# A change to a kernel

A Trainium2 kernel in raw Bass. Each change is traced through the code before it is run; then its result is given, and at the end why.

## The inputs

From the reference program:

~~~python
D_MODEL = 1024
BATCH = 1
SEQ = 1024
DEPTH = 2
DEC_BATCH = 8
DEC_SEQ = 1
PAST_LEN = 8192
PAGE_SIZE = 128
N_MIXERS = 2
N_DN_LAYERS = (DEPTH + 1) // 2
N_S5_LAYERS = DEPTH // 2
DN_QK_HEADS = 8
DN_V_HEADS = 16
DN_HEAD_K = 128
DN_HEAD_V = 128
DN_KEY_DIM = DN_QK_HEADS * DN_HEAD_K
DN_VAL_DIM = DN_V_HEADS * DN_HEAD_V
DN_CONV_DIM = 2 * DN_KEY_DIM + DN_VAL_DIM
DN_CONV_W = 4
DN_CHUNK = 64
DN_IN_DIM = DN_CONV_DIM + DN_VAL_DIM + 2 * DN_V_HEADS
S5_GROUP = 16
S5_GROUPS = D_MODEL // S5_GROUP
S5_STATE = 64
FFN_HIDDEN = -(-(8 * D_MODEL) // (3 * 256)) * 256
EPS = 1e-6
kernel_name = 'hybrid_gdn_s5_decoder_step'
~~~

The reference program's inputs, by name, type and shape:

~~~text
x_prompt: float32 [1, 1024, 1024]
x_sample: float32 [8, 1, 1024]
state_dn_ssm: float32 [1, 8, 16, 128, 128]
state_dn_conv: float32 [1, 8, 3, 4096]
state_s5_re: float32 [1, 8, 64, 64]
state_s5_im: float32 [1, 8, 64, 64]
norm_mix_g: float32 [2, 1024]
norm_ffn_g: float32 [2, 1024]
final_norm_g: float32 [1024]
w_dn_in: float32 [1, 1024, 6176]
dn_conv_w: float32 [1, 4, 4096]
dn_a_log: float32 [1, 16]
dn_dt_bias: float32 [1, 16]
dn_norm_g: float32 [1, 128]
w_dn_out: float32 [1, 2048, 1024]
s5_a_re: float32 [1, 64, 64]
s5_a_im: float32 [1, 64, 64]
s5_log_dt: float32 [1, 64]
s5_b_re: float32 [1, 64, 64, 16]
s5_b_im: float32 [1, 64, 64, 16]
s5_c_re: float32 [1, 64, 16, 64]
s5_c_im: float32 [1, 64, 16, 64]
s5_d: float32 [1, 1024]
w_s5_glu: float32 [1, 1024, 2048]
w_ffn_in: float32 [2, 1024, 5632]
w_ffn_out: float32 [2, 2816, 1024]
~~~

## The kernel

This version passes the check below. Parts that the changes do not touch are left out, as marked.

~~~python
import math
from contextlib import ExitStack
import itertools
import numpy as np
import concourse.bass as bass
from concourse import mybir
F32 = mybir.dt.float32
F32R = mybir.dt.float32r
ALU = mybir.AluOpType
AF = mybir.ActivationFunctionType
P = 128
D = 1024
KT = D // P
T = 1024
# ... lines 15 to 18 left out
HQK, HV = 8, 16
CONVW = 4
# ... lines 21 to 25 left out
QCH = 2
NQ = T // CH // QCH
# ... lines 28 to 38 left out
def build(nc, dr, plan):
    ctx = ExitStack()
    with ctx:
# ... lines 42 to 53 left out
        ident = sb("ident", [P, P])
        gains = sb("gains", [P, 5, KT])
        ps = ctx.enter_context(nc.psum_tensor("ps", [P, 8, 512], F32))
# ... lines 57 to 59 left out
        lev_done = sem("lev_done")
        const_ready = sem("const_ready")
# ... lines 62 to 85 left out
        sems = {"PE": sem("pe_steps"), "ACT": sem("act_steps"), "DVE": sem("dve_steps"), "POOL": sem("pool_steps")}
        class Eng:
# ... lines 88 to 92 left out
            def go(self, ins, *names):
                ins.then_inc(sems[self.who], 1)
                self.n += 1
                for name in names:
                    if name is not None:
                        plan[(self.who, self.pfx + name)] = self.n
                return ins
            def until(self, who, value):
                if value > self.seen.get(who, 0):
                    self.e.wait_ge(sems[who], value)
                    self.seen[who] = value
            def after(self, who, name):
                value = plan.get((who, self.pfx + name))
                if value is None:
                    plan["missing"].add((who, self.pfx + name))
                    value = 1
                self.until(who, value)
# ... lines 110 to 120 left out
            def bank(self, name):
                b = plan.get(("bank", self.pfx + name))
                if b is None:
                    plan["missing"].add(("bank", self.pfx + name))
                    b = 0
                return b
# ... lines 127 to 158 left out
        def blk(n):
            return slice(n * NB, (n + 1) * NB)
# ... lines 161 to 166 left out
        def project(p, u, bank, name, ready=None):
# ... lines 168 to 215 left out
        def norm_pe(p, banks=0):
# ... lines 217 to 239 left out
        def sums(p, n, bank, last=False):
# ... lines 241 to 275 left out
        def norm_blocks_dve(v, gi, ready=None):
# ... lines 277 to 282 left out
            for k in range(NC3 * KT + 2):
                n, kt = divmod(k, KT)
                if n < NC3:
# ... lines 286 to 288 left out
                    v.go(V.scalar_tensor_tensor(ring(nh, k), x[:, kt, blk(n)], gains[:, gi, kt:kt + 1], nr[:, blk(n)], ALU.mult, ALU.mult), f"h{n}.{kt}")
                if k >= 2:
                    n, kt = divmod(k - 2, KT)
                    v.after("ACT", f"hi{n}.{kt}")
                    v.go(V.tensor_tensor(hlo[:, kt, blk(n)], ring(nh, k - 2), hhi[:, kt, blk(n)].bitcast(F32), ALU.subtract), f"lo{n}.{kt}")
# ... lines 294 to 303 left out
        def m_(name, shape):
            mix[name] = sb(name, shape, F32, mixc)
            return mix[name]
# ... lines 307 to 313 stand in the diff
        drw = m_("drw", [P, B // 2, P])
        drt = drw[0:B, 0]
        S0 = m_("S0", [P, B, P])
        vnew = m_("vnew", [P, 2, P])
        S = m_("S", [P, 2, P])
        ohi = sb("ohi", [P, 2, N], F32R, mixc)
        olo = sb("olo", [P, 2, N], F32R, mixc)
        tabs = m_("tabs", [P, 6, KT, HV])
        stab = m_("stab", [P, 2, HV, B])
        tg = m_("tg", [P, 6, 2, KT])
        cw = m_("cw", [P, HQK, 4, CONVW])
        cst = m_("cst", [P, 4, 3, B])
        cso = m_("cso", [P, 4, 3, B])
# ... lines 327 to 334 stand in the diff
        nsq = qkv[:, 0:2]
        nr = zb[:, 1]
        nh = qkv[:, 2:4]
        ba = zb[:, 0]
        bst = dwork[:, 0:8].rearrange("p a b c -> p a (b c)")
        def pro_pe(p):
            p.e.wait_ge(const_ready, 1)
            def low_bank(who, name):
                plan[("bank", p.pfx + name)] = int(name[-1])
# ... lines 344 to 348 left out
            p.e.wait_ge(const_ready, 6)
            for c in range(KT):
                ins = nc.tensor.transpose(ps[:, 0, c * 32:(c + 1) * 32], ba[0:32, c * P:(c + 1) * P], ident[0:32, 0:32])
            ins = nc.tensor.transpose(ps[0:B, 1, 0:32], ba[0:32, T:N], ident[0:32, 0:32])
# ... lines 353 to 359 left out
        def pro_act(a):
            a.e.wait_ge(const_ready, 1)
# ... lines 362 to 382 left out
        def pro_dve(v):
# ... lines 384 to 386 left out
            nb_ = KT * HV
            v.e.wait_ge(in_par, 16 * 6)
            for t in range(2):
                src = ps[:, 0, 0:256].rearrange("p (c f) -> p c f", f=32)[:, :, 16 * t:16 * t + 16]
# ... lines 391 to 403 left out
            g3 = bst[:, 3, 0:nb_ + 16].rearrange("p (c h) -> p c h", h=HV)
            v.do(V.scalar_tensor_tensor(g3, g3, -1.0, bst[:, 5, 0:HV].unsqueeze(1).to_broadcast([P, KT + 1, HV]), ALU.mult, ALU.mult))
            flat = lambda a_: a_.rearrange("p c h -> p (c h)")
            gp = bst[:, 6, 256:384].rearrange("p (i q h c) -> p i q h c", i=HQK, q=NQ, h=2)
            g_ = bst[:, 3, 0:nb_].rearrange("p (q c i h) -> p i q h c", q=NQ, c=QCH, i=HQK)
            for c in range(QCH):
                for h in range(2):
                    v.go(V.tensor_copy(gp[:, :, :, h, c], g_[:, :, :, h, c]))
            v.do(V.tensor_scalar(flat(tabs[:, 0]), bst[:, 1, 0:nb_], -1.0, None, ALU.mult))
            for j, s_ in ((0, 3), (1, 1)):
                i0 = bst[0:B, s_, nb_:nb_ + 16].unsqueeze(2).to_broadcast([B, HV, B])
                i1 = ident[0:B, 0:B].unsqueeze(1).to_broadcast([B, HV, B])
                v.do(V.tensor_tensor(bst[0:B, 7, 128 * j:128 * j + 128].rearrange("p (h b) -> p h b", b=B), i0, i1, ALU.mult))
            v.do(V.tensor_copy(flat(tabs[:, 1]), bst[:, 3, 0:nb_]), "g")
            v.after("ACT", "dt")
            v.do(V.tensor_tensor(R(1), par[:, 0], R(0), ALU.mult))
            v.do(V.tensor_tensor(R(2), par[:, 1], R(0), ALU.mult), "rth")
# ... lines 421 to 427 stand in the diff
            r = 4 * (NQ * i + q)
            return keep_rows[t_, r:r + 4].rearrange("r n -> (r n)").unsqueeze(0).to_broadcast([P, 4 * P])
        def mix_rows(sp, i):
# ... lines 431 to 437 stand in the diff
                if i_ or q:
                    sp.after("PE", quad_ahead(i_, q) + f"o{QCH - 1}")
                sp.e.dma_start(f4(EG), row_of(1, i_, q)).then_inc(eg_in, 16)
            def delta_row(i_, h, k):
                n = 2 * i_ + h
                if k == 0:
                    sp.after("ACT", f"{i_}.drow{h}")
# ... lines 445 to 448 left out
                    if n:
                        sp.after("DVE", f"{i_}.snew0.1" if h else f"{i_ - 1}.snew1.1")
                else:
                    sp.after("DVE", f"{i_}.snew{h}.0")
                    sp.e.wait_ge(drw_in, 32 * n + 16)
                sp.e.dma_start(drw[:, :, :].rearrange("p b v -> p (b v)"), keep_del[4 * k:4 * k + 4].rearrange("b v -> (b v)").unsqueeze(0).to_broadcast([P, 4 * P])).then_inc(drw_in, 16)
# ... lines 455 to 458 left out
            else:
# ... lines 460 to 469 left out
                dec_row(i + 1, 0)
                eg_row(i, 3)
# ... lines 472 to 479 stand in the diff
        SAMPLE_QUAD = {0: 0, 2: 1}
        def f4(a_):
            return a_.rearrange("p a b -> p (a b)")
        def gate_cols(q):
            return slice(QCH * CH * q, QCH * CH * (q + 1)) if q < NQ else slice(T, N)
        def gate_buf(w):
            return gsq[:, :, 0:w] if w > B else gsq[:, :, QCH * CH:]
        def chunk(q, c):
            return slice((QCH * q + c) * CH, (QCH * q + c + 1) * CH)
        def quad_ahead(i, q):
            return f"{i}.{q - 1}." if q else f"{i - 1}.{NQ - 1}."
        def piece_at(q, s):
            if s not in PIECE_SLOTS[q]:
                return None
            k = sum(len(t) for t in PIECE_SLOTS[:q]) + PIECE_SLOTS[q].index(s)
            return k % KT, k // KT
# ... lines 496 to 502 stand in the diff
                held[b] = (who, name)
                plan[("bank", p.pfx + name)] = b
                return b
            def take(who, name):
                nonlocal dense
                dense += 1
                return use(DENSE[(dense - 1) % 7], who, name)
            def aside(who, name, free_at):
                b = min(free, key=lambda k: (free[k], k))
                free[b] = free_at
                return use(b, who, name)
            def dense_steps(i, t):
                u = unit("mix", i, t)
                s = wait_weights(p, u)
                for n in range(NC3):
                    b = take("ACT", f"{i}.cv{t}.{n}" if t < 4 else f"{i}.z{t - 4}.{n}")
# ... lines 519 to 531 left out
            def gate(g, w, bank=take):
                p.after("DVE", g + "osq")
                b = bank("ACT", g + "oln")
                p.go(nc.tensor.matmul(ps[:, b, 0:2 * w], ones[:, :], gate_buf(w), start=True, stop=True), g + "ones")
            def norm(i, j):
                p.after("DVE", f"{i}.sq{j}")
                for n in range(NC3):
                    b = take("ACT", f"{i}.ln{j}.{n}")
                    p.go(nc.tensor.matmul(ps[:, b, 0:NB], ones[:, :], sqr[j][:, blk(n)], start=True, stop=True), f"{i}.nk{j}.{n}")
            def gram(i, q, bank):
                g = f"{i}.{q}."
                p.after("DVE", f"{i}.qn1")
                b = bank("DVE", g + "NT")
                for t in range(2):
                    for c in range(QCH):
# ... lines 547 to 585 stand in the diff
            def out_piece(e, m, n, bank):
                u = unit("mix", e, 6 + m // 4)
                s = wait_weights(p, u)
                p.after("DVE", f"{e}.{n + 1}.olo")
                b = bank("DVE", f"{e}.x{m}.{n}")
                k = 0
                for kt in range(2):
                    c = kt * 512 + (m % 4) * P
                    for w, r in ((whi, ohi), (whi, olo), (wlo, ohi)):
                        ins = nc.tensor.matmul(ps[:, b, 0:NB], w[:, s, c:c + P], r[:, kt, blk(n)], start=k == 0, stop=k == 5)
# ... lines 596 to 599 left out
            def slot(i, q, s):
                g = f"{i}.{q}."
                h = SAMPLE_QUAD.get(q)
                now = (i * NQ + q) * SLOTS + s
                def until(d):
                    return lambda who, name: aside(who, name, now + d)
# ... lines 606 to 611 left out
                if s == 5 and h is not None:
# ... lines 613 to 616 left out
                    for n in range(B):
                        ins = nc.tensor.matmul(ps[:, b, 2 * n:2 * n + 2], S0[:, n], qkv[:, 0:2, T + n], start=True, stop=True)
# ... lines 619 to 621 left out
                if s == 7 and q + 1 < NQ:
                    gram(i, q + 1, until(1))
                if s == 10:
                    if q == 0:
                        p.after("ACT", f"{i}.silu3")
                    b = aside("ACT", g + "vb", now)
                    for j in range(4):
                        ins = nc.tensor.transpose(ps[:, b, j * P:(j + 1) * P], qkv[:, 2 + j // 2, chunk(q, j % 2)], ident[:, :])
                    p.go(ins, g + "vT")
                if s == 7 and h is not None:
                    p.after("DVE", f"{i}.delta{h}")
                    b = aside("ACT", f"{i}.drow{h}", now + 1)
                    p.go(nc.tensor.transpose(ps[0:B, b, 0:P], sdel[:, 1, h, :], ident[:, :]), f"{i}.drow{h}")
                if s == 11:
                    b = aside("DVE", g + "kd", now + 2)
                    for c in range(QCH):
# ... lines 638 to 693 stand in the diff
                    if i:
                        chain(e, NQ - 1, k)
                        if k == 0:
                            gate(f"{e}.{NQ - 2}.", QCH * CH)
                for k, _ in enumerate(dense_steps(i, 1)):
                    if i and k < 2:
                        chain(e, NQ - 1, 6 + k)
                    if i and k == 4:
                        gate(f"{e}.{NQ - 1}.", QCH * CH)
# ... lines 703 to 708 left out
                for _ in dense_steps(i, 4):
                    pass
# ... lines 711 to 719 stand in the diff
                chain(e, NQ - 1, k)
                out_piece(e, k, 0, take)
            gate(f"{e}.{NQ - 1}.", QCH * CH)
            for n in (1, 2):
                for m in range(KT):
                    out_piece(e, m, n, take)
        def mix_act(a):
            A = nc.scalar
            def evac(i, t):
                g = f"{i}."
                if t >= 2 and i:
# ... lines 731 to 742 stand in the diff
            def root(i, j):
                g = f"{i}."
                for n in range(NC3):
                    a.after("PE", g + f"nk{j}.{n}")
                    a.go(A.activation(sqr[j][:, blk(n)], ps[:, a.bank(g + f"ln{j}.{n}"), 0:NB], AF.Ln, bias=eps_t[:, 0:1]), g + f"ln{j}.{n}")
                a.after("ACT", g + f"ln{j}.{NC3 - 1}")
                a.go(A.activation(sqr[j], sqr[j], AF.Exp, scale=-0.5), g + f"nr{j}")
            def gate_r(g, w):
                a.after("PE", g + "ones")
                a.do(A.activation(gate_buf(w), ps[:, a.bank(g + "oln"), 0:2 * w].rearrange("p (h n) -> p h n", h=2), AF.Ln, bias=eps_t[:, 0:1], scale=1.0 / P), g + "oln")
                a.go(A.activation(gate_buf(w), gate_buf(w), AF.Exp, scale=-0.5), g + "or")
            def gate_hi(g, cols, free):
                if free is not None:
                    a.after("PE", free)
                a.after("DVE", g + "og")
                a.go(A.activation(ohi[:, :, cols], qkv[:, 2:4, cols], AF.Copy), g + "ohi")
            def decay(i, q):
                g = f"{i}.{q}."
                a.after("DVE", g + "diff")
                a.go(A.activation(f4(DEC[q % 2]), f4(DEC[q % 2]), AF.Exp), g + "expd")
# ... lines 763 to 769 stand in the diff
                cc = QCH * q + c
                if k % 4 == 1:
                    if c:
# ... lines 773 to 782 stand in the diff
                    chain(i, q - 1, CHAIN_SLOT[s])
                if s == 3 and q >= 2:
                    gate_r(f"{i}.{q - 2}.", QCH * CH)
# ... lines 786 to 813 left out
            def state_out(i):
                a.after("DVE", f"{i}.{NQ - 1}.S{QCH - 1}")
                A.dma_start(dr["sp"][i], S[:, :, :]).then_inc(out_sp, 16)
            A.dma_start(cst[:, :, :, :], dr["cin"][0]).then_inc(in_conv, 16)
            A.dma_start(S0[:, :, :], dr["sin"][0, :, 0:B]).then_inc(in_state, 16)
            for i in range(HQK):
# ... lines 820 to 849 left out
                for t in range(2):
                    for n in range(NC3):
                        a.after("PE", g + f"c{4 + t}.{n}")
                        a.go(A.activation(zb[:, t, blk(n)], ps[:, a.bank(g + f"z{t}.{n}"), 0:NB], AF.Silu), g + f"z{t}.{n}")
                        if t == 1 and n == 1:
                            first_t(i, 0)
                A.preload_act_table_set(LOGEXP)
                for q in range(NQ):
# ... lines 858 to 869 stand in the diff
            e = HQK - 1
            gate_r(f"{e}.{NQ - 2}.", QCH * CH)
# ... lines 872 to 876 left out
            gate_r(f"{e}.{NQ - 1}.", QCH * CH)
# ... lines 878 to 883 left out
        def mix_dve(v):
            V = nc.vector
# ... lines 886 to 892 stand in the diff
                    v.go(V.tensor_copy(tg[:, t_], src[:, i:i + 1].rearrange("p a h c -> p (a h) c")))
                v.do(V.tensor_copy(sdel[:, 4:6], stab[:, :, :, :].rearrange("p t (g h) b -> p t g h b", h=2)[:, :, i:i + 1].rearrange("p t a h b -> p t (a h) b")), f"{i}.tab")
            def conv(i, t):
                g = f"{i}."
                if t == 0:
                    v.e.wait_ge(in_conv, 16 * (i + 1))
# ... lines 899 to 905 stand in the diff
                    if j:
                        v.after("DVE", g + f"t{t}.{j - 1}")
                    v.go(V.scalar_tensor_tensor(o, pre[:, t % 2, j:j + T], w[:, j:j + 1], o, ALU.mult, ALU.add), g + f"t{t}.{j}")
# ... lines 909 to 911 left out
                v.go(V.tensor_copy(cpo[:, t], pre[:, t % 2, T:T + 3]))
                v.go(V.tensor_copy(cso[:, t, 0:2], cst[:, t, 1:3]))
                v.go(V.tensor_copy(cso[:, t, 2], pre[:, t % 2, 3 + T:3 + N]), g + f"conv{t}")
            def gate_sq(i, q):
                g = f"{i}.{q}."
                cols = gate_cols(q)
                if q < NQ:
                    v.after("ACT", g + f"o{QCH - 1}")
                else:
                    v.after("DVE", f"{i}.so1")
                v.go(V.tensor_tensor(gate_buf(cols.stop - cols.start), qkv[:, 2:4, cols], qkv[:, 2:4, cols], ALU.mult), g + "osq")
# ... lines 923 to 941 left out
            def pairs(ap):
                return ap.rearrange("p (c n) -> p c n", n=P)
            def decay(i, q):
                g = f"{i}.{q}."
                v.e.wait_ge(dec_in[q % 2], 16 * (NQ // 2 * i + q // 2 + 1))
                for j in range(4):
                    c = QCH * q + j % 2
                    M = DEC[q % 2][:, j]
                    v.go(V.scalar_tensor_tensor(M, M, tg[:, 5, j // 2, c:c + 1], incl[:, :], ALU.subtract, ALU.min), g + "diff")
            def triangle(i, q):
                g = f"{i}.{q}."
                v.after("PE", g + "G")
                v.after("ACT", g + "expd")
                if q >= 2:
                    v.after("PE", f"{i}.{q - 2}.o{QCH - 1}")
                b = v.bank(g + "NT")
                M = DEC[q % 2]
                for h in range(2):
                    v.go(V.tensor_tensor(ATT[q % 2][:, 2 * h:2 * h + 2], pairs(ps[:, b, 0:256]), M[:, 2 * h:2 * h + 2], ALU.mult), g + "ATT")
                v.after("DVE", g + "ATT")
# ... lines 962 to 974 stand in the diff
                for h in range(2):
                    v.go(V.tensor_tensor(EG[:, 2 * h:2 * h + 2], EG[:, 2 * h:2 * h + 2], pairs(qkv[:, 1, QCH * q * CH:QCH * (q + 1) * CH]), ALU.mult), g + "qg")
            def scale_k(i, q):
                g = f"{i}.{q}."
                v.after("PE", g + "kT")
                b = v.bank(g + "kd")
                for h in range(2):
                    v.go(V.tensor_tensor(KD[:, 2 * h:2 * h + 2], pairs(ps[:, b, 0:256]), tg[:, 3, h, QCH * q:QCH * (q + 1)].unsqueeze(2).to_broadcast([P, QCH, P]), ALU.mult), g + "kd")
# ... lines 983 to 992 stand in the diff
                cc = QCH * q + c
                if k % 4 == 0:
                    v.after("PE", g + f"kS{c}")
# ... lines 996 to 1006 stand in the diff
                v.go(V.tensor_tensor(x[:, m, blk(n)], ps[:, v.bank(f"{e}.x{m}.{n}"), 0:NB], x[:, m, blk(n)], ALU.add), f"{e}.x{m}.{n}")
            def sample_add(i, q, k):
# ... lines 1009 to 1012 left out
                for n in range(4):
                    c = T + 4 * k + n
                    v.go(V.scalar_tensor_tensor(S0[:, 4 * k + n], drw[:, n], qkv[:, 0, c:c + 1], S0[:, 4 * k + n], ALU.mult, ALU.add), f"{i}.snew{h}.{k}")
# ... lines 1016 to 1076 left out
            for i in range(HQK):
# ... lines 1078 to 1105 left out
                for q in range(NQ):
                    gq = f"{i}.{q}."
                    Y = YY[q % 2]
                    for l in range(1, 7):
                        slot(i, q, 2 * (l - 1))
                        if l < 5:
                            level_mask(i, q, l + 1)
# ... lines 1113 to 1129 stand in the diff
            chain(e, NQ - 1, 0)
            scale_q(e, NQ - 1)
            gate_mul(e, NQ - 2)
# ... lines 1133 to 1143 left out
            gate_sq(e, NQ - 1)
            gate_mul(e, NQ - 1)
            gate_lo(e, NQ - 1)
# ... lines 1147 to 1153 stand in the diff
            def take(who, name):
                nonlocal turn
                b = turn % 8
                if held[b] is not None:
                    p.after(*held[b])
                held[b] = (who, name)
                plan[("bank", p.pfx + name)] = b
                turn += 1
                return b
            return take
        def ffn_pe(ph):
            def body(p):
                take = rotation(p)
                sums(p, 0, take)
                sums(p, 1, take)
                def block_ready(n):
                    if n == 1:
                        sums(p, 2, take)
# ... lines 1172 to 1208 left out
        def store_y(a, n, k0, k1):
            a.after("DVE", f"y{n}.{k1 - 1}")
            nc.scalar.dma_start(dr["y"][:, k0:k1, blk(n)], x[:, k0:k1, blk(n)]).then_inc(out_y, 16)
# ... lines 1212 to 1256 left out
        def ffn_dve(ph):
            def body(v):
# ... lines 1259 to 1266 left out
                for f in range(NF + 1):
                    if f < NF:
                        side = common if f < 2 else table_dve(v, f) if ph == "ffn0" else iter(())
                        def aside(share):
                            left = share
                            while left > 0:
                                left -= next(side, share)
# ... lines 1274 to 1593 left out
        def s5_pool(g):
            G = nc.gpsimd
# ... lines 1596 to 1752 left out
        def glu_pe(p):
            free = [None] * 8
            k = 0
            def take(drain):
# ... lines 1757 to 1760 left out
                free[b] = drain
# ... lines 1762 to 1808 left out
        def _(sp):
            for k, (dst, src) in enumerate(((gains, "gains"), (alog, "alog"), (cw, "cw"), (ng, "ng"), (par, "par"))):
                sp.dma_start(dst[tuple([slice(None)] * len(dst.shape))], dr[src]).then_inc(in_par, 16)
            sp.dma_start(dskip[:, :, :], dr["d"].rearrange("(q m) k -> m k q", m=32), allow_slow_non_contiguous=True).then_inc(in_par, 16)
            for n in range(NC3):
                sp.dma_start(x[:, :, blk(n)], dr["x"][:, :, blk(n)]).then_inc(in_x[n], 16)
# ... lines 1815 to 1821 left out
            done = 0
            for i in range(HQK + 1):
                k = 4 if i == 0 else place[unit("mix", 0, 5)] + 5 if i == 1 else place[unit("mix", i - 2, 7)] + 3
                weights(done, k)
                done = k
                mix_rows(E, i)
            weights(done, glu0 + 4)
# ... lines 1829 to 1831 left out
        def _(pool):
            G = nc.gpsimd
            G.memset(ones[:, :], 1.0)
# ... lines 1835 to 1841 stand in the diff
            select(ident[:, :], ones[:, :], [[-1, P]], 0, 1, ALU.is_equal)
# ... lines 1843 to 1861 stand in the diff
            def split(k0, k1):
                for k in range(k0, k1):
# ... lines 1864 to 1866 left out
                        pool.wait_ge(sems["PE"], plan.get(("PE", f"unit{stream[k - 2]}"), 1))
                    G.tensor_tensor(wtick[:, 1:2], wtick[:, 0:1], wtick[:, 0:1], ALU.add)
                    G.tensor_copy(whi[:, slot, :], wraw[:, slot, :]).then_inc(w_hi, 1)
                    pool.wait_ge(w_hi, k + 1)
                    G.tensor_tensor(wlo[:, slot, :], wraw[:, slot, :], whi[:, slot, :].bitcast(F32), ALU.subtract).then_inc(w_split, 1)
# ... lines 1872 to 1896 left out
    ins, outs = _shapes()
# ... lines 1898 to 1901 left out
def kernel(**inp):
    import concourse.bacc as _bacc
    from concourse.bass_utils import run_bass_kernel_spmd as _run
    I = {k: np.asarray(v) for k, v in inp.items()}
    A = {}
# ... lines 1907 to 1937 left out
    def tiles(a):
        t = a.reshape(a.shape[:-1] + (32, P))
        order = [[HQK + g, g, 2 * HQK + 2 * g, 2 * HQK + 2 * g + 1] for g in range(HQK)]
        return t[..., np.array(order), :]
    A["cw"] = tiles(I["dn_conv_w"][0]).transpose(3, 1, 2, 0)
# ... lines 1943 to 1982 left out
~~~

## The check

Each version is built for the chip and then run in the instruction-level simulator with its race detector on. The run must end, and the outputs must be finite and agree with the reference within bounds. A version can fail by a data race, a semaphore race, a deadlock, NaN or inf, wrong values, a read of memory that it has not written, or a refusal by the build. The simulator fills memory that was never written with NaN and refuses most reads of bytes that still belong to an earlier tile.

## Change 1, to the kernel above

~~~diff
--- before.py
+++ after.py
@@ -307,7 +307,9 @@
         qkv = m_("qkv", [P, 4, N])
         zb = m_("zb", [P, 2, N])
         incl = m_("incl", [P, P])
-        lev = m_("lev", [P, 7, P])
+        LV, H = 6, P // 2
+        lev = m_("lev", [P, LV, H])
+        idh = m_("idh", [P, H])
         dwork = m_("dwork", [P, 12, 4, P])
         gsq = m_("gsq", [P, 2, QCH * CH + B])
         upin, slow = gsq[:, 0, 0:P], gsq[:, 1, 0:P]
@@ -327,8 +329,12 @@
         cpo = m_("cpo", [P, 4, 3])
         ng = m_("ng", [P, 1])
         sdel = m_("sdel", [P, 6, 2, B])
-        NM, PP, TT_, ATT_0, Y_1, VB, ATT_1, KD, EG, DEC_0, DEC_1, Y_0 = (dwork[:, i] for i in range(12))
+        ATT_0, VB, ATT_1, KD, EG, DEC_0, DEC_1, Y_0 = (dwork[:, i] for i in (3, 5, 6, 7, 8, 9, 10, 11))
+        Y_1 = m_("yinv1", [P, 4, P])
         YY, ATT, DEC = (Y_0, Y_1), (ATT_0, ATT_1), (DEC_0, DEC_1)
+        NM, PP = (dwork[:, 0].rearrange("p a b -> p (a b)")[:, k * 4 * H:(k + 1) * 4 * H].rearrange("p (j n) -> p j n", n=H) for k in range(2))
+        TT_, YC = (dwork[:, 1].rearrange("p a b -> p (a b)")[:, k * 4 * H:(k + 1) * 4 * H].rearrange("p (j n) -> p j n", n=H) for k in range(2))
+        wide = dwork[:, 9:11].rearrange("p t a b -> p (t a b)")[:, 0:LV * P].rearrange("p (l n) -> p l n", n=P)
         flat_work = dwork[:, :, :, :].rearrange("p a b c -> p (a b c)")
         pre = flat_work[:, 0:2 * (3 + N)].rearrange("p (a n) -> p a n", a=2)
         sqr = [flat_work[:, 2 * (3 + N) + j * N:2 * (3 + N) + (j + 1) * N] for j in range(2)]
@@ -421,7 +427,7 @@
             v.after("ACT", "stab")
             v.do(V.tensor_copy(flat(tabs[:, 5]), ps[:, 2, 0:128]))
             v.do(V.tensor_copy(stab[:, 1].rearrange("p h b -> p (h b)"), ps[:, 3, 128:256]))
-        alog = m_("alog", [P, 2, HV])
+        alog = dwork[:, 8].rearrange("p a b -> p (a b)")[:, 0:2 * HV].rearrange("p (t h) -> p t h", h=HV)
         keep_del = nc.dram_tensor("keep_del", (B, P), F32, kind="Internal").ap()
         keep_rows = nc.dram_tensor("keep_rows", (2, P, P), F32, kind="Internal").ap()
         def row_of(t_, i, q):
@@ -431,7 +437,7 @@
             def dec_row(i_, q):
                 if i_ < HQK:
                     if i_ or q >= 2:
-                        sp.after("PE", f"{i_}.{q - 2}.P6.1" if q >= 2 else f"{i_ - 1}.{q + 2}.P6.1")
+                        sp.after("PE", f"{i_}.{q - 2}.P6" if q >= 2 else f"{i_ - 1}.{q + 2}.P6")
                     sp.e.dma_start(f4(DEC[q % 2]), row_of(0, i_, q)).then_inc(dec_in[q % 2], 16)
             def eg_row(i_, q):
                 sp.after("DVE", f"{i_}.qn1")
@@ -472,8 +478,14 @@
                 dec_row(i + 1, 1)
         CONV = ["k", "q", "v0", "v1"]
         SLOTS = 12
-        H = P // 2
-        DENSE = (0, 1, 2, 4, 5, 6, 7)
+        COL_P, COL_T, COL_Y, COL_T0 = 0, P, 0, P
+        TILES = [(half ^ h, h, c) for half in range(2) for c in range(2) for h in range(2)]
+        DENSE = (0, 1, 2, 3, 5, 6, 7)
+        LEV_A, LEV_B, CB = (0, 1), (2, 3), 4
+        def both(banks, col):
+            return ps[:, banks[0]:banks[0] + 2, col:col + P]
+        def side_by(a_):
+            return a_.rearrange("p (h c) n -> p h (c n)", c=2)
         PIECE_SLOTS = ((0, 1, 2, 3, 4, 6, 7, 9), (0, 2, 3, 4, 6, 7), (0, 3, 4, 6, 7), (0, 3, 4, 6, 7))
         CHAIN_SLOT = {0: 0, 1: 1, 2: 2, 3: 3, 6: 4, 7: 5, 8: 6, 9: 7}
         CHAIN_SUMS = {0: 0, 4: 3, 6: 4, 10: 7}
@@ -496,7 +508,7 @@
         def mix_pe(p):
             held = {}
             dense = 0
-            free = {4: 0, 5: 0, 6: 0, 7: 0}
+            free = {5: 0, 6: 0, 7: 0}
             def use(b, who, name):
                 if b in held:
                     p.after(*held[b])
@@ -547,39 +559,41 @@
                         d = (2 * t + c) * P
                         ins = nc.tensor.matmul(ps[:, b, d:d + P], qkv[:, 0, chunk(q, c)], qkv[:, 1 - t, chunk(q, c)], start=True, stop=True)
                 p.go(ins, g + "G")
-            def first_t(i, q, bank):
+            def tiles(banks, col, lhsT, rhs):
+                for half, h, c in TILES:
+                    r = slice(H * half, H * half + H)
+                    ins = nc.tensor.matmul(ps[r, banks[h], col + c * H:col + (c + 1) * H], lhsT(r, 2 * h + c), rhs(r, 2 * h + c), start=True, stop=True)
+                return ins
+            def first_t(i, q):
                 g = f"{i}.{q}."
                 p.after("DVE", g + "Y0")
-                b = bank("ACT", g + "T0")
-                for j in range(4):
-                    ins = nc.tensor.transpose(ps[:, b, j * P:(j + 1) * P], YY[q % 2][:, j], ident[:, :])
-                p.go(ins, g + "T0t")
+                p.go(tiles(LEV_B, COL_T0, lambda r, j: YC[r, j], lambda r, j: idh[r, :]), g + "T0t")
             def chain(i, q, k):
                 g = f"{i}.{q}."
                 c = k // 4
                 Y, A = YY[q % 2], ATT[q % 2]
                 if k % 4 == 0:
                     p.after("DVE", g + f"S{c - 1}" if c else (f"{i}.{q - 1}.S{QCH - 1}" if q else f"{i}.S0"))
-                    b = use(3, "DVE", g + f"X{c}")
+                    b = use(CB, "DVE", g + f"X{c}")
                     for h in range(2):
                         ins = nc.tensor.matmul(ps[:, b, h * P:(h + 1) * P], qkv[:, 0, chunk(q, c)], S[:, h], start=True, stop=True)
                     p.go(ins, g + f"kS{c}")
                 elif k % 4 == 1:
                     p.after("DVE", g + "Y6")
-                    b = use(3, "ACT", g + f"vn{c}")
+                    b = use(CB, "ACT", g + f"vn{c}")
                     for h in range(2):
                         ins = nc.tensor.matmul(ps[:, b, 256 + h * P:256 + (h + 1) * P], Y[:, 2 * h + c], VB[:, 2 * h + c], start=True, stop=True)
                     p.go(ins, g + f"vn{c}")
                 elif k % 4 == 2:
                     p.after("DVE", g + "qg")
-                    b = use(3, "ACT", g + f"o{c}")
+                    b = use(CB, "ACT", g + f"o{c}")
                     for h in range(2):
                         nc.tensor.matmul(ps[:, b, h * P:(h + 1) * P], S[:, h], EG[:, 2 * h + c], start=True, stop=False)
                         ins = nc.tensor.matmul(ps[:, b, h * P:(h + 1) * P], vnew[:, h], A[:, 2 * h + c], start=False, stop=True)
                     p.go(ins, g + f"o{c}")
                 else:
                     p.after("DVE", g + "kd")
-                    b = use(3, "DVE", g + f"S{c}")
+                    b = use(CB, "DVE", g + f"S{c}")
                     for h in range(2):
                         ins = nc.tensor.matmul(ps[:, b, 256 + h * P:256 + (h + 1) * P], KD[:, 2 * h + c], vnew[:, h], start=True, stop=True)
                     p.go(ins, g + f"S{c}")
@@ -638,56 +652,39 @@
                         ins = nc.tensor.transpose(ps[:, b, c * P:(c + 1) * P], qkv[:, 0, chunk(q, c)], ident[:, :])
                     p.go(ins, g + "kT")
                     if q + 1 < NQ:
-                        first_t(i, q + 1, until(0))
+                        first_t(i, q + 1)
                 piece = piece_at(q, s)
                 if piece and i:
                     out_piece(i - 1, piece[0], piece[1], until(1))
             def last_level(i, q):
                 gq = f"{i}.{q}."
                 Y = YY[q % 2]
-                for h in range(2):
-                    p.after("DVE", gq + f"T5.{h}")
-                    b = use(h, "ACT", gq + f"P6.{h}")
-                    for c in range(QCH):
-                        j = 2 * h + c
-                        ins = nc.tensor.matmul(ps[:, b, c * P:c * P + H], DEC[q % 2][:, j], TT_[:, j, 0:H], start=True, stop=True)
-                    p.go(ins, gq + f"P6.{h}")
+                p.after("DVE", gq + "T5")
+                for j in range(4):
+                    ins = nc.tensor.matmul(ps[H:P, LEV_A[0], j * H:(j + 1) * H], DEC[q % 2][0:H, j, H:P], TT_[0:H, j], start=True, stop=True)
+                p.go(ins, gq + "P6")
                 slot(i, q, 11)
-                p.after("ACT", gq + "P6.1")
+                p.after("ACT", gq + "P6")
                 p.after("DVE", gq + "Y5")
-                b = use(2, "DVE", gq + "Y6")
+                b = aside("DVE", gq + "Y6", (i * NQ + q + 1) * SLOTS)
                 for j in range(4):
-                    ins = nc.tensor.matmul(ps[0:H, b, j * P:j * P + H], PP[:, j, 0:H], Y[:, j, H:P], start=True, stop=True)
+                    ins = nc.tensor.matmul(ps[0:H, b, j * H:(j + 1) * H], PP[H:P, j], Y[H:P, j, H:P], start=True, stop=True)
                 p.go(ins, gq + "PY6")
             def levels(i, q):
                 gq = f"{i}.{q}."
-                Y = YY[q % 2]
                 for l in range(1, 7):
                     slot(i, q, 2 * (l - 1))
                     if l == 6:
                         last_level(i, q)
                         break
                     p.after("DVE", gq + f"NM{l}")
-                    for h in range(2):
-                        p.after(*(("DVE", gq + f"T{l - 1}.{h}") if l > 1 else ("ACT", gq + "T0")))
-                        b = use(h, "ACT", gq + f"P{l}.{h}")
-                        for c in range(QCH):
-                            j = 2 * h + c
-                            ins = nc.tensor.matmul(ps[:, b, c * P:(c + 1) * P], NM[:, j], TT_[:, j], start=True, stop=True)
-                        p.go(ins, gq + f"P{l}.{h}")
+                    p.after(*(("DVE", gq + f"T{l - 1}") if l > 1 else ("ACT", gq + "T0")))
+                    p.go(tiles(LEV_A, COL_P, lambda r, j: NM[r, j], lambda r, j: TT_[r, j]), gq + f"P{l}")
                     slot(i, q, 2 * (l - 1) + 1)
-                    for h in range(2):
-                        p.after("ACT", gq + f"P{l}.{h}")
-                        p.after("DVE", gq + f"Y{l - 1}")
-                        b = use(h, "DVE", gq + f"T{l}.{h}")
-                        for c in range(QCH):
-                            j = 2 * h + c
-                            ins = nc.tensor.matmul(ps[:, b, 256 + c * P:256 + (c + 1) * P], Y[:, j], PP[:, j], start=True, stop=True)
-                        p.go(ins, gq + f"TP{l}.{h}")
-                    b = use(2, "DVE", gq + f"Y{l}")
-                    for j in range(4):
-                        ins = nc.tensor.matmul(ps[:, b, j * P:(j + 1) * P], PP[:, j], Y[:, j], start=True, stop=True)
-                    p.go(ins, gq + f"PY{l}")
+                    p.after("ACT", gq + f"P{l}")
+                    p.after("DVE", gq + f"Y{l - 1}")
+                    p.go(tiles(LEV_A, COL_T, lambda r, j: YC[r, j], lambda r, j: PP[r, j]), gq + f"TP{l}")
+                    p.go(tiles(LEV_B, COL_Y, lambda r, j: PP[r, j], lambda r, j: YC[r, j]), gq + f"PY{l}")
             for i in range(HQK):
                 e = i - 1
                 for k, _ in enumerate(dense_steps(i, 0)):
@@ -711,9 +708,17 @@
                 gram(i, 0, take)
                 for k, _ in enumerate(dense_steps(i, 5)):
                     if k == 3:
-                        first_t(i, 0, take)
+                        for b in LEV_B:
+                            use(b, "ACT", f"{i}.0.T0")
+                        first_t(i, 0)
+                for b in LEV_A + LEV_B:
+                    p.after(*held[b])
                 for q in range(NQ):
                     levels(i, q)
+                held[LEV_A[0]] = ("ACT", f"{i}.{NQ - 1}.P6")
+                held[LEV_A[1]] = ("DVE", f"{i}.{NQ - 1}.T5")
+                for b in LEV_B:
+                    held[b] = ("DVE", f"{i}.{NQ - 1}.Y5")
             e = HQK - 1
             gate(f"{e}.{NQ - 2}.", QCH * CH)
             for k in range(8):
@@ -731,12 +736,11 @@
                     a.after("DVE", f"{i - 1}.{NQ - 1}.olo")
                 if t >= 2:
                     a.after("DVE", g + f"conv{t - 2}")
-                a.after("DVE", g + "tcw")
                 for n in range(NC3):
                     a.after("PE", g + f"c{t}.{n}")
                     src = ps[:, a.bank(g + f"cv{t}.{n}"), 0:NB]
                     a.go(A.activation(pre[:, t % 2, 3 + n * NB:3 + (n + 1) * NB], src, AF.Copy), g + f"pre{t}")
-                    a.go(A.activation(qkv[:, t, blk(n)], src, AF.Copy, scale=tcw[:, t, 3:4]), g + f"cv{t}.{n}", g + f"cv{t}")
+                    a.go(A.activation(qkv[:, t, blk(n)], src, AF.Copy, scale=cw[:, i, t, 3:4]), g + f"cv{t}.{n}", g + f"cv{t}")
             def silu(i, t):
                 a.after("DVE", f"{i}.conv{t}")
                 a.go(A.activation(qkv[:, t, :], qkv[:, t, :], AF.Silu), f"{i}.silu{t}")
@@ -763,7 +767,7 @@
             def first_t(i, q):
                 g = f"{i}.{q}."
                 a.after("PE", g + "T0t")
-                a.go(A.activation(f4(TT_), ps[:, a.bank(g + "T0"), :], AF.Copy), g + "T0")
+                a.go(A.activation(side_by(TT_), both(LEV_B, COL_T0), AF.Copy), g + "T0")
             def chain(i, q, k):
                 g = f"{i}.{q}."
                 c = k // 4
@@ -773,10 +777,10 @@
                         a.after("PE", g + f"S{c - 1}")
                     a.after("PE", g + f"vn{c}")
                     for h in range(2):
-                        a.go(A.activation(vnew[:, h], ps[:, 3, 256 + h * P:256 + (h + 1) * P], AF.Copy, scale=tg[:, 0, h, cc:cc + 1]), g + f"vn{c}")
+                        a.go(A.activation(vnew[:, h], ps[:, CB, 256 + h * P:256 + (h + 1) * P], AF.Copy, scale=tg[:, 0, h, cc:cc + 1]), g + f"vn{c}")
                 elif k % 4 == 2:
                     a.after("PE", g + f"o{c}")
-                    a.go(A.activation(qkv[:, 2:4, chunk(q, c)], ps[:, 3, 0:256].rearrange("p (h n) -> p h n", h=2), AF.Copy), g + f"o{c}")
+                    a.go(A.activation(qkv[:, 2:4, chunk(q, c)], ps[:, CB, 0:256].rearrange("p (h n) -> p h n", h=2), AF.Copy), g + f"o{c}")
             def slot(i, q, s):
                 g = f"{i}.{q}."
                 if q and s in CHAIN_SLOT:
@@ -858,12 +862,13 @@
                     gq = f"{i}.{q}."
                     for l in range(1, 7):
                         slot(i, q, 2 * (l - 1))
-                        for h in range(2):
-                            a.after("PE", gq + f"P{l}.{h}")
-                            if l > 1:
-                                a.after("PE", gq + f"PY{l - 1}")
-                            w = P if l < 6 else H
-                            a.go(A.activation(PP[:, 2 * h:2 * h + 2, 0:w], ps[:, h, 0:256].rearrange("p (c n) -> p c n", n=P)[:, :, 0:w], AF.Copy), gq + f"P{l}.{h}")
+                        a.after("PE", gq + f"P{l}")
+                        if l > 1:
+                            a.after("PE", gq + f"PY{l - 1}")
+                        if l < 6:
+                            a.go(A.activation(side_by(PP), both(LEV_A, COL_P), AF.Copy), gq + f"P{l}")
+                        else:
+                            a.go(A.activation(PP[H:P], ps[H:P, LEV_A[0], 0:4 * H].rearrange("p (j n) -> p j n", n=H), AF.Copy), gq + "P6")
                         slot(i, q, 2 * (l - 1) + 1)
                     if q + 1 < NQ:
                         first_t(i, q + 1)
@@ -886,7 +891,6 @@
             def tables(i):
                 if i:
                     v.after("ACT", quad_ahead(i, 0) + f"vn{QCH - 1}")
-                v.go(V.tensor_copy(tcw[:, :, :], cw[:, i:i + 1].rearrange("p a t w -> p (a t) w")), f"{i}.tcw")
                 v.go(V.memset(pre[:, :, 0:3], 0.0), f"{i}.pad")
                 for t_ in range(6):
                     src = tabs[:, t_].rearrange("p c (g h) -> p g h c", h=2)
@@ -899,7 +903,7 @@
                     if i:
                         v.e.wait_ge(out_conv, 32 * i)
                 v.after("ACT", g + f"cv{t}")
-                w = tcw[:, t]
+                w = cw[:, i, t]
                 o = qkv[:, t, 0:T]
                 os_ = qkv[:, t, T:N]
                 for j in range(3):
@@ -962,13 +966,14 @@
                 for j in range(4):
                     c = QCH * q + j % 2
                     v.go(V.scalar_tensor_tensor(M[:, j], ps[:, b, (2 + j % 2) * P:(3 + j % 2) * P], tg[:, 0, j // 2, c:c + 1], M[:, j], ALU.mult, ALU.mult), g + "NT")
+                v.after("DVE", g + "NT")
+                v.go(V.tensor_copy(M[H:P, :, 0:H], M[H:P, :, H:P]), g + "NTc")
             def first_y(i, q):
                 g = f"{i}.{q}."
-                v.after("DVE", g + "NT")
-                Y = YY[q % 2]
-                v.go(V.tensor_tensor(Y, DEC[q % 2], lev[:, 0].unsqueeze(1).to_broadcast([P, 4, P]), ALU.mult), g + "Y0a")
+                v.after("DVE", g + "NTc")
+                v.go(V.tensor_tensor(YC, DEC[q % 2][:, :, 0:H], lev[:, 0].unsqueeze(1).to_broadcast([P, 4, H]), ALU.mult), g + "Y0a")
                 v.after("DVE", g + "Y0a")
-                v.go(V.tensor_tensor(Y, Y, ident[:, :].unsqueeze(1).to_broadcast([P, 4, P]), ALU.add), g + "Y0")
+                v.go(V.tensor_tensor(YC, YC, idh[:, :].unsqueeze(1).to_broadcast([P, 4, H]), ALU.add), g + "Y0")
             def scale_q(i, q):
                 g = f"{i}.{q}."
                 v.e.wait_ge(eg_in, 16 * (NQ * i + q + 1))
@@ -983,10 +988,10 @@
             def level_mask(i, q, l):
                 g = f"{i}.{q}."
                 if l > 1:
-                    v.after("PE", g + f"P{l - 1}.1")
+                    v.after("PE", g + f"P{l - 1}")
                 elif q:
-                    v.after("PE", f"{i}.{q - 1}.P6.1")
-                v.go(V.tensor_tensor(NM, DEC[q % 2], lev[:, l].unsqueeze(1).to_broadcast([P, 4, P]), ALU.mult), g + f"NM{l}")
+                    v.after("PE", f"{i}.{q - 1}.P5")
+                v.go(V.tensor_tensor(NM, DEC[q % 2][:, :, 0:H], lev[:, l].unsqueeze(1).to_broadcast([P, 4, H]), ALU.mult), g + f"NM{l}")
             def chain(i, q, k):
                 g = f"{i}.{q}."
                 c = k // 4
@@ -996,11 +1001,11 @@
                     v.after("ACT", g + "vb")
                     for h in range(2):
                         j = 2 * h + c
-                        v.go(V.scalar_tensor_tensor(VB[:, j], ps[:, 3, h * P:(h + 1) * P], tg[:, 2, h, cc:cc + 1], VB[:, j], ALU.mult, ALU.subtract), g + f"X{c}")
+                        v.go(V.scalar_tensor_tensor(VB[:, j], ps[:, CB, h * P:(h + 1) * P], tg[:, 2, h, cc:cc + 1], VB[:, j], ALU.mult, ALU.subtract), g + f"X{c}")
                 elif k % 4 == 3:
                     v.after("PE", g + f"S{c}")
                     for h in range(2):
-                        v.go(V.scalar_tensor_tensor(S[:, h], S[:, h], tg[:, 4, h, cc:cc + 1], ps[:, 3, 256 + h * P:256 + (h + 1) * P], ALU.mult, ALU.add), g + f"S{c}")
+                        v.go(V.scalar_tensor_tensor(S[:, h], S[:, h], tg[:, 4, h, cc:cc + 1], ps[:, CB, 256 + h * P:256 + (h + 1) * P], ALU.mult, ALU.add), g + f"S{c}")
                     v.after("DVE", g + f"S{c}")
             def add_x(e, m, n):
                 v.after("PE", f"{e}.out{m}.{n}")
@@ -1113,17 +1118,19 @@
                         elif l == 6 and q + 1 < NQ:
                             level_mask(i, q + 1, 1)
                         v.after("DVE", gq + f"Y{l - 1}")
-                        for h in range(2):
-                            hh = slice(2 * h, 2 * h + 2)
-                            if l < 6:
-                                v.after("PE", gq + f"TP{l}.{h}")
-                                v.go(V.tensor_tensor(TT_[:, hh], pairs(ps[:, h, 256:512]), TT_[:, hh], ALU.add), gq + f"T{l}.{h}")
+                        if l < 6:
+                            v.after("PE", gq + f"TP{l}")
+                            v.go(V.tensor_tensor(side_by(TT_), both(LEV_A, COL_T), side_by(TT_), ALU.add), gq + f"T{l}")
                         v.after("PE", gq + f"PY{l}")
-                        y4 = ps[:, 2, :].rearrange("p (j n) -> p j n", n=P)
-                        if l < 6:
-                            v.go(V.tensor_tensor(Y, y4, Y, ALU.add), gq + f"Y{l}")
+                        if l < 5:
+                            v.go(V.tensor_tensor(side_by(YC), both(LEV_B, COL_Y), side_by(YC), ALU.add), gq + f"Y{l}")
+                        elif l == 5:
+                            for half in range(2):
+                                r = slice(H * half, H * half + H)
+                                four = lambda a_: a_.rearrange("p (h c) n -> p h c n", c=2)
+                                v.go(V.tensor_tensor(four(Y[r, :, r]), both(LEV_B, COL_Y)[r].rearrange("p h (c n) -> p h c n", n=H), four(YC[r]), ALU.add), gq + "Y5")
                         else:
-                            v.go(V.tensor_copy(Y[0:H, :, H:P], y4[0:H, :, 0:H]), gq + f"Y{l}")
+                            v.go(V.tensor_copy(Y[0:H, :, H:P], ps[0:H, v.bank(gq + "Y6"), 0:4 * H].rearrange("p (j n) -> p j n", n=H)), gq + "Y6")
                         slot(i, q, 2 * (l - 1) + 1)
             e = HQK - 1
             gate_sq(e, NQ - 2)
@@ -1147,7 +1154,6 @@
             for n in (1, 2):
                 for m in range(KT):
                     add_x(e, m, n)
-        tcw = m_("tcw", [P, 4, CONVW])
         def rotation(p):
             held = [None] * 8
             turn = 0
@@ -1835,7 +1841,7 @@
             G.memset(wtick[:, :], 0.0)
             G.memset(eps_t[:, 0:1], EPS).then_inc(const_ready, 1)
             G.memset(incl[:, :], 3.0e38)
-            G.memset(lev[:, :, :], 1.0).then_inc(const_ready, 1)
+            G.memset(wide, 1.0).then_inc(const_ready, 1)
             pool.wait_ge(const_ready, 2)
             def select(out, in_, pattern, base, cm, op=ALU.is_ge, fill=0.0):
                 return G.affine_select(out=out, in_=in_, compare_op=op, fill=fill, base=base, pattern=pattern, channel_multiplier=cm)
@@ -1843,19 +1849,28 @@
             select(upin[:, :], ones[:, :], [[1, P]], 0, -1)
             select(incl[:, :], incl[:, :], [[1, P]], 0, -1, fill=-30000.0)
             select(slow[:, :], ones[:, :], [[-1, P]], -1, 1).then_inc(const_ready, 1)
-            for l in range(7):
-                s = 1 << l
-                nb_ = P // (2 * s)
-                m = lev[:, l].rearrange("p (a t b) -> p a t b", t=2, b=s)
+            for l in range(LV):
+                m = wide[:, l].rearrange("p (a t b) -> p a t b", t=2, b=1 << l)
                 G.memset(m[:, :, 0, :], 0.0).then_inc(const_ready, 1) if l == 0 else G.memset(m[:, :, 0, :], 0.0).then_inc(lev_done, 1)
             pool.wait_ge(const_ready, 4)
-            pool.wait_ge(lev_done, 6)
-            for l in range(7):
+            pool.wait_ge(lev_done, LV - 1)
+            for l in range(LV):
                 s = 1 << l
-                m = lev[:, l].rearrange("p (a t b) -> p a t b", t=2, b=s)[:, :, 1, :]
+                m = wide[:, l].rearrange("p (a t b) -> p a t b", t=2, b=s)[:, :, 1, :]
                 select(m, m, [[-2 * s, P // (2 * s)], [0, s]], 0, 1).then_inc(lev_done, 1)
-                pool.wait_ge(lev_done, 6 + 2 * l + 1)
+                pool.wait_ge(lev_done, LV - 1 + 2 * l + 1)
                 select(m, m, [[2 * s, P // (2 * s)], [0, s]], s - 1, -1).then_inc(lev_done, 1)
+            pool.wait_ge(lev_done, 3 * LV - 1)
+            done = 3 * LV - 1
+            for half in range(2):
+                r = slice(H * half, H * half + H)
+                G.tensor_copy(lev[r, :, :], wide[r, :, r]).then_inc(lev_done, 1)
+                pool.wait_ge(lev_done, done + 1)
+                G.tensor_copy(idh[r, :], ident[r, r]).then_inc(lev_done, 1)
+                pool.wait_ge(lev_done, done + 2)
+                G.memset(YY[half][H:P, :, 0:H], 0.0).then_inc(lev_done, 1)
+                pool.wait_ge(lev_done, done + 3)
+                done += 3
             G.memset(eps_t[:, 3:4], 0.0).then_inc(const_ready, 1)
             pool.wait_ge(const_ready, 5)
             G.memset(eps_t[:, 2:3], 0.0).then_inc(const_ready, 1)
~~~

### Trace

1. Hunks in order.
- Buffers: `lev` becomes `[P,6,64]`. `idh` and `yinv1` are new. NM/PP share dwork slot 0, TT_/YC share slot 1, and `wide` lies on slots 9-10.
- `alog` moves to slot 8, and `tcw` goes.
- The DEC refill waits on `P6`. DENSE gains bank 3 and loses 4, LEV_A=(0,1), LEV_B=(2,3), CB=4, and `free` has three banks.
- PE: `tiles`, `first_t`, chain bank, `last_level`, `levels`, and `held` at both ends of the quads.
- ACT: `evac` scale, `first_t`, vn/o banks, and P copies.
- DVE: `tables`, conv weights, `NTc`, `first_y`, `level_mask`, the chain bank, and T/Y updates.
- Pool: masks built in `wide` and packed into `lev`, `idh` copied from `ident`, and two Y corners zeroed.

2. Space. `lev` goes from 3584 to 1536 bytes, `idh` adds 256, `yinv1` 2048, `alog` gives back 128 and `tcw` 64. The net is +64 bytes per partition. The total is not printed, so nothing more can be formed.

3. Pool counts. `const_ready` reaches 1, 2, 3, 4 as before. `lev_done` gets 5 memset increments (l=1..5). Loop l=0: the wait is for 6, then a second increment gives 7. For l=1 the first select gives 8 and the wait is 5+3=8. For l=5 the wait is 16, and the second select gives 17 = 3*6-1. The packing then waits 18 to 20 and 21 to 23 after each instruction. Every read of `wide` is complete before `const_ready` 5, so also before 6.

4. Does the first DEC DMA land on `wide` too early? `dec_row(0,0)` has no PE wait. Its source `keep_rows` holds gate rows that derive from `ba` transposes, and `pro_pe` issues those after `p.e.wait_ge(const_ready, 6)`. The data dependence closes it; the lines that write `keep_rows` are left out.

5. Slot 8 and `alog`. `bst` is slots 0-7, so the prologue does not overlap it. With B=8 and N=1032, `pre` ends at 2070 floats and `sqr[1]` at 4134, so `sqr[1]` covers `alog` at 4096-4127. Those writes come in the mixer after the table computation, and EG is filled after `qn1`. The name is bound before any phase body runs. The printed lines show no clash.

6. Removing the `tcw` wait. ACT now reads `cw` itself and, for t = 0 and 1, `evac` writes `pre` after only `c{t}.{n}`. For i>0, PE `c0.0` follows `PY6`, which waited for `Y5`, the last DVE use of YC. NM, TT_ and ATT_0 were last read by PE earlier in its order. For i=0, the last DVE read of `bst` stands at `g`, before the DVE wait for ACT `stab`; the ACT lines behind it are left out. `cw` arrived by `in_par`, for which DVE waited 96.

7. Algebra. `NTc` puts the lower diagonal block at columns 0:64 of rows 64:128, so `DEC[:,:,0:H]` stacks both diagonal blocks. `lev[r]` comes from `wide[r,:,r]`, and levels 0..5 cover s=1..32, exactly a 64-block. `tiles` contracts 64 rows with matching lhsT and rhs partitions. The products NM^T T, Y^T P and P^T Y are the old ones restricted to diagonal blocks. At level 6 the old rows H:P of P are `DEC[0:H,H:P]^T T00`, as the upper partition block of T has zeros in the other factor. The new P6 computes those rows, and PY6 uses `Y[H:P,H:P]`, because the old `Y[0:H,H:P]` was zero.

8. Is all of Y written? `Y5` writes both diagonal blocks, `Y6` the upper right, and the lower left is the Pool memset. For q even that is slot 11, floats 5632-6143, past `pre`, `sqr` and `bst`. Nothing printed overwrites it. `yinv1` has its own bytes. The Pool write is ahead of `const_ready` 6.

9. Shapes. `side_by` makes `[P,2,128]` and `both` gives `[P,2,128]`; `tiles` puts h in the bank and c at 64c, so the layouts agree. TILES over half^h covers both partition halves in both banks, so no column is unwritten. One bank gets two row tiles, e.g. bank 0 rows 0:64 in the third matmul, rows 64:128 in the fifth. The Trainium skill's PSUM page says different row tiles must not hit one bank at once, while its measured error was for one bank and quadrant. These are different quadrants. On the chip this is the delicate part; each matmul is a single start/stop group, so no partial sum is cleared.

10. Level loop at l=2. PE waits for `NM2` and `T1`, then writes LEV_A columns 0:128. ACT waits for `P2` and `PY1`, and copies. PE waits for `P2` and `Y1`, writes LEV_A columns 128:256, then LEV_B columns 0:128. DVE reads LEV_A after `TP2` while PE writes LEV_B: different banks. P3 waits for `T2`, PY3's group waits for `Y2`. No bank has two engines at once.

11. Quad boundary. T0t of q+1 writes LEV_B after `Y0`. YC is now single: could `first_y(q+1)` overwrite YC before `Y5`? The DVE slot number is left out. PE issues the gram at s=7, `first_t` at s=11. A slot from 9 on is after `Y5`, whose `PY5` wait also covers the PE reads. Unresolved on the printed lines, but compatible. ACT's TT_ write waits for `T0t`, which PE issues after P6. P1 waits for ACT `T0`, later than ACT `P6`. NM of q+1 waits for P5, its last reader. The DEC refill after P6 is behind its last read.

12. Deadlock by banks. In `dense_steps(i,5)` at k=3, `use` waits on old holders of 2 and 3. The holder could be `z1.1`; ACT evacuates that before `first_t`. With two yields per block, k=3 is the end of block 1, which fits ACT's order; the yield lines are left out. Block 2 may hold bank 2 or 3 and waits for ACT `T0`, already fed. Then the loop waits for all four holders before P1.

13. Three aside banks. At s=10 `vb` has free time now, at s=11 `kd` has now+2. `Y6` takes the minimum, hence not the `kd` bank, whose evacuation may follow Y6. Its candidates are the `vb` bank or an older one, evacuated by then. Bank 3 in DENSE meets the DVE prologue copy `ps[:, 3, 128:256]`; bank 2 is taken earlier with the same kind of copy just before it, and the wait on PE that covers both is left out.

14. Weighing. No printed line gives a failure. The riskiest access is the single YC written by `first_y(q+1)`, closed by DVE order after `Y5` if its slot is 9 or later; next is the k=3 bank use. The forecast is a pass, with a race as the leading alternative.

Verdict before the run: it passes the check (chance of passing: 73 in 100).

### Result

The version failed with a data race.

~~~text
RaceCondition: Single-core race (core 0)
WRITE(dwork) without proper synchronization with prior op READ(dwork) which is DVE instruction #179, but this WRITE is only synchronized with DVE instructions through #176.
Prior Instruction I-6083 : DVE TensorTensor wait:S[pe_steps]>=74 out=[dt.float32@dwork_set+5632:[[6144, 64], [128, 4], [1, 64]]] in=[dt.float32@ps_set+1024:[[4096, 64], [512, 2], [1, 128]], dt.float32@dwork_set+768:[[6144, 64], [1, 256]]] op=AluOpType.add  update:S[dve_steps]++1
Current Instruction I-6086 : DVE TensorTensor wait:S[dve_steps]>=176 out=[dt.float32@dwork_set+768:[[6144, 128], [1, 256]]] in=[dt.float32@dwork_set+5120:[[6144, 128], [128, 4], [1, 64]], dt.float32@lev_set:[[384, 128], [0, 4], [1, 64]]] op=AluOpType.mult  update:S[dve_steps]++1
~~~

## Trying a fix

Steps 11 and 14 left this open. The READ, #179, is the first half of `Y5` for q=0, adding from `dwork`+768, `YC`. The WRITE, I-6086, is `first_y`'s `Y0a` for q=1, waiting only through 176, `NTc`. Code order is no completion wait: `first_y` needs the previous quad's `Y5`.

~~~diff
--- before.py
+++ after.py
@@ -971,4 +971,6 @@
             def first_y(i, q):
                 g = f"{i}.{q}."
+                if q:
+                    v.after("DVE", f"{i}.{q - 1}.Y5")
                 v.after("DVE", g + "NTc")
                 v.go(V.tensor_tensor(YC, DEC[q % 2][:, :, 0:H], lev[:, 0].unsqueeze(1).to_broadcast([P, 4, H]), ALU.mult), g + "Y0a")
~~~

`Y5` names its second half, so the wait covers both reads of `YC`, and the earlier `NTc` if its count is lower. The instruction order in the message puts `Y5` before `Y0a`, so the wait cannot block itself. At q=0 the `NTc` wait stands behind the older uses. No bytes or increments are added. A fault in the cross-head reuse of slots 0 and 1, or in the bank holds, may still be hidden. Chance of passing: 77 in 100.

The patched version deadlocked.

~~~text
DeadlockException: Deadlock detected!
simulate(): machine quiescent with 64 timeline(s) still parked — deadlock:
  core 0 I-1111: parked on SemWait { wait: SyncWait { sync_type: semaphore, id: 143, ant_name: Some("pe_steps"), wait_mode: sem_ge_imm, wait_value: Some(310), wait_reg: None }, receive_overhead_ns: 35 }
  core 0 I-1112: parked on DeviceAcquire { device: Engine { engine: Pool, component: WAIT_STAGE }, role: OTHER, parts: DeviceParts { mask: 65535, mode: 0 } }
  core 0 I-1114: parked on DeviceAcquire { device: Engine { engine: Pool, component: WAIT_STAGE }, role: OTHER, parts: DeviceParts { mask: 65535, mode: 0 } }
  core 0 I-1116: parked on DeviceAcquire { device: Engine { engine: Pool, component: WAIT_STAGE }, role: OTHER, parts: DeviceParts { mask: 65535, mode: 0 } }
[cut]
~~~

### A second try, on top of the first

The race is gone; a deadlock it hid now shows. Pool (I-1111) waits for `pe_steps` 310, likely the last piece of output unit 6, in head 1. The change cut `free` to three banks. At q=0 and q=2 slot 5 takes one bank and slot 6's piece another; slot 7 takes a third for `gram`, then two for `drow` and its piece, so slot 6's bank returns. `until(1)` marks it free at 7, but DVE runs slot 7 after `T4` and `Y4`, which need `TP4` and `PY4`, behind PE's slot 7. If its `add_x` stands there, likely, the wait closes a cycle. Pieces must leave slots 6 and 7 of the sample quads; slots 8 and 9 are free, and q=1, without samples, can take one. A fourth aside bank would undo the bank layout.

~~~diff
--- before.py
+++ after.py
@@ -487,5 +487,5 @@
         def side_by(a_):
             return a_.rearrange("p (h c) n -> p h (c n)", c=2)
-        PIECE_SLOTS = ((0, 1, 2, 3, 4, 6, 7, 9), (0, 2, 3, 4, 6, 7), (0, 3, 4, 6, 7), (0, 3, 4, 6, 7))
+        PIECE_SLOTS = ((0, 1, 2, 3, 4, 8, 9), (0, 2, 3, 4, 6, 7, 8), (0, 3, 4, 8, 9), (0, 3, 4, 6, 7))
         CHAIN_SLOT = {0: 0, 1: 1, 2: 2, 3: 3, 6: 4, 7: 5, 8: 6, 9: 7}
         CHAIN_SUMS = {0: 0, 4: 3, 6: 4, 10: 7}
~~~

The counts 7, 7, 5, 5 still make 24 pieces, and only piece 7 moves to another quad. At slot 7 of q=0 and q=2, `gram` and `drow` find banks from slot 4 or earlier, or the sample's. Slot 8 reuses banks after `PY4`, and `Y6` can take slot 9's, drained before it. The risk is an unprinted line that relies on the old slots, or a cycle elsewhere, since the DVE slot of `add_x` is inferred. Chance of passing: 62 in 100.

The patched version passed the check.

The passing run bears out both hunks together; the patched version was not run on a chip. The wait cures the race, and the slot hunk was needed beside it but never run alone. That `add_x` stands at DVE slot 7 was guessed from left-out lines. "Pieces must leave slots 6 and 7" is too strong: with slot 6's piece moved, a piece at slot 7 could take a bank from slot 5 or earlier. "Slots 8 and 9 are free" holds for q=2 only: at q=0 slot 9 already had a piece, so one piece went to slot 8 there and one to q=1. The patch keeps the three banks and gives up only the old placing of pieces.

## Why change 1 failed

The rule comes from the first message: queue order on the DVE does not count, and the write must be synchronized through the read. Before the change `first_y` filled `YY[q % 2]`, so two consecutive quads used different bytes.

The second rule is one of banks. The time that `until` stores says in which slot the holder is drained, not that PE may wait for it in that same slot. In an odd slot the DVE first waits for products that PE issues after its own slot, so a bank that the DVE drains in that slot must not come back there. Four banks in `free` kept such a reuse apart; with three, the sample quads reached it. The slot of `add_x` is inferred, and the printed part of the deadlock message shows only the Pool's waits, so this cycle is the likely one and not a reported one.

Chip harm from the race is unclear: the Trainium skill's PSUM page calls the VectorE queue strict FIFO, and its VectorE page reports stale values for a read-after-write on that engine, while this race is a write-after-read. Not run.

The trace in hindsight. Step 11 reached the right buffer and the right pair and called the point unresolved, but took as its safe case "A slot from 9 on is after `Y5`", and step 14 repeated this as "closed by DVE order after `Y5`". The wait on `PY5` covers PE's reads of YC, not those of the DVE `Y5` adds.

For the race the printed code shows that no wait of the level loop covers `Y5`; the rest of the DVE `slot` is left out, so that no wait stands there is known from the message. `v.after("DVE", gq + f"Y{l - 1}")` names `Y5` only when l=6, behind `slot(i, q, 10)`. Slot 11, the only slot behind that wait, is excluded: the DVE reaches it after waiting on `PY6`, which PE issues only after its own slot 11, where `first_t` waits on `Y0`. The kernel's own `v.after("DVE", g + "Y0a")` between two neighbouring DVE instructions shows that it expects such waits.

Step 13 counted the three aside banks at slots 10 and 11 only. Slot 7 of q=0 and q=2 asks for three at once, right after the piece of slot 6. That much is printed; the DVE slot that drains the piece is not, so the deadlock could be suspected there but not proven.

To carry over. When a change folds a double buffer into a single one, find for the first write of each new round a semaphore wait or an explicit drain that covers the last read of the old round, even where both instructions are on the DVE queue. When it also cuts a pool of banks, count the takers at the busiest slot, and check that each reused bank is drained without work that stands behind that slot.
